# A change to a kernel

A Trainium2 kernel in raw Bass. Each change is traced through the code before it is run; then its result is given, and at the end why.

## The inputs

From the reference program:

~~~python
D_MODEL = 1024
BATCH = 1
SEQ = 128
DEPTH = 2
DEC_BATCH = 1
DEC_SEQ = 2048
PAST_LEN = 256
GRID_W = 64
N_MIXERS = 2
N_ATTN_LAYERS = (DEPTH + 1) // 2
N_MLSTM_LAYERS = DEPTH // 2
HEAD_DIM = 64
N_HEADS = D_MODEL // HEAD_DIM
N_KV_HEADS = N_HEADS // 4
GROUP = N_HEADS // N_KV_HEADS
WINDOW = 128
QBLK = 128
KWIN = QBLK + 2 * WINDOW
ROPE_BASE = 10000.0
ATTN_Q_DIM = N_HEADS * HEAD_DIM
ATTN_KV_DIM = N_KV_HEADS * HEAD_DIM
ATTN_IN_DIM = 2 * ATTN_Q_DIM + 2 * ATTN_KV_DIM
M_HEADS = 8
M_HD = D_MODEL // M_HEADS
M_DIM = M_HEADS * M_HD
M_CHUNK = 64
M_IN_DIM = 5 * M_DIM + 4 * M_HEADS
EPS = 1e-6
kernel_name = 'hybrid_dit_swa_mlstm_step'
_drawn_inputs = setup_inputs
def setup_inputs(seed: int = 0) -> dict:
    key = jax.random.key(seed)
    ks = jax.random.split(key, 24)
    def nrm(k, shape, s):
        return s * jax.random.normal(k, shape, dtype=jnp.float32)
    D = D_MODEL
    i_bias = nrm(ks[19], (N_MLSTM_LAYERS, 2, M_HEADS), 0.1)
    f_bias = 3.0 + nrm(ks[20], (N_MLSTM_LAYERS, 2, M_HEADS), 0.5)
    b_gates = jnp.stack([i_bias[:, 0], f_bias[:, 0], i_bias[:, 1], f_bias[:, 1]], axis=1).reshape(N_MLSTM_LAYERS, 4 * M_HEADS)
    return {
        'x_prompt': nrm(ks[0], (BATCH, SEQ, D), 1.0),
        'x_sample': nrm(ks[1], (DEC_BATCH, DEC_SEQ, D), 1.0),
        'cache_k': nrm(ks[2], (DEC_BATCH, N_ATTN_LAYERS, PAST_LEN, N_KV_HEADS, HEAD_DIM), 1.0),
        'cache_v': nrm(ks[3], (DEC_BATCH, N_ATTN_LAYERS, PAST_LEN, N_KV_HEADS, HEAD_DIM), 1.0),
        'state_C': nrm(ks[4], (DEC_BATCH, N_MLSTM_LAYERS, 2, M_HEADS, M_HD, M_HD), 0.5),
        'state_n': nrm(ks[5], (DEC_BATCH, N_MLSTM_LAYERS, 2, M_HEADS, M_HD), 0.5),
        'state_m': nrm(ks[6], (DEC_BATCH, N_MLSTM_LAYERS, 2, M_HEADS), 0.5),
        'c': nrm(ks[7], (DEC_BATCH, D), 1.0),
        'c_ctx': nrm(ks[8], (D,), 1.0),
        'attn_norm_w': 1.0 + nrm(ks[9], (N_ATTN_LAYERS, D), 0.02),
        'attn_ada_w': nrm(ks[10], (N_ATTN_LAYERS, D, 3 * D), 0.5 * D ** -0.5),
        'attn_ada_b': nrm(ks[11], (N_ATTN_LAYERS, 3 * D), 0.02),
        'attn_w_in': nrm(ks[12], (N_ATTN_LAYERS, D, ATTN_IN_DIM), D ** -0.5),
        'attn_sink': nrm(ks[13], (N_ATTN_LAYERS, N_HEADS), 0.5),
        'attn_w_out': nrm(ks[14], (N_ATTN_LAYERS, ATTN_Q_DIM, D), ATTN_Q_DIM ** -0.5),
        'mlstm_norm_w': 1.0 + nrm(ks[15], (N_MLSTM_LAYERS, D), 0.02),
        'mlstm_ada_w': nrm(ks[16], (N_MLSTM_LAYERS, D, 3 * D), 0.5 * D ** -0.5),
        'mlstm_ada_b': nrm(ks[17], (N_MLSTM_LAYERS, 3 * D), 0.02),
        'mlstm_w_in': nrm(ks[18], (N_MLSTM_LAYERS, D, M_IN_DIM), D ** -0.5),
        'mlstm_b_gates': b_gates,
        'mlstm_w_out': nrm(ks[21], (N_MLSTM_LAYERS, M_DIM, D), M_DIM ** -0.5),
        'final_norm_w': 1.0 + nrm(ks[22], (D,), 0.02),
    }
def setup_inputs(seed=0):
    import zlib
    import numpy as np
    out = dict(_drawn_inputs(seed))
    spreads = {}
    factors = {'state_m': 11.548,
     'attn_norm_w': 2.898,
     'attn_sink': 64.0,
     'final_norm_w': 21.443,
     'cache_k': 8.0,
     'cache_v': 8.0,
     'state_C': 3.294,
     'state_n': 3.922}
    for name, (base, spread) in spreads.items():
        noise = np.random.default_rng([zlib.crc32(name.encode()), seed]).standard_normal(out[name].shape)
        drawn = base * np.exp(spread * noise) if base else spread * noise
        out[name] = __import__('jax').numpy.asarray(drawn.astype(out[name].dtype))
    for name, factor in factors.items():
        out[name] = (out[name] * factor).astype(out[name].dtype)
    return out
~~~

## The kernel

This version passes the check below. Parts that the changes do not touch are left out, as marked.

~~~python
import math
from contextlib import ExitStack
import concourse.bass as bass
from concourse import mybir
F32 = mybir.dt.float32
F32R = mybir.dt.float32r
BF16 = mybir.dt.bfloat16
ALU = mybir.AluOpType
ACT = mybir.ActivationFunctionType
AX = mybir.AxisListType
ds = bass.ds
P = 128
D = 1024
KT = D // P
SAMPLE = 2048
NS = SAMPLE // P
CTX = NS
NT = NS + 1
T = NT * P
PAST = 256
HD = 64
NKV = 4
NHEAD = 16
MH = 8
MHD = 128
EPS = 1e-6
BIG = 1.0e30
GROUPS = [(0, 4), (4, 8), (8, 11), (11, 14), (14, 17)]
NG = len(GROUPS)
KLAT = PAST
# ... lines 31 to 48 left out
def all_heads(eng, n, body):
    with eng.Fori(0, n - 1) as h:
        body(h, False)
    body(n - 1, True)
def at(n):
    return n + 1
def settle(E, eng):
    eng.sem_inc(E.s_tick, 1)
def phase_pre(E):
    nc = E.nc
    with ExitStack() as ctx:
        sb = lambda n, s, d=F32: ctx.enter_context(nc.sbuf_tensor(n, s, d))
        sem = lambda n: E.semaphore(n)
        s_ident, s_vecrows, s_wmask, s_cond, s_bias = (sem(x) for x in (
            "ident_loaded", "vec_rows_loaded", "window_mask_loaded", "cond_loaded", "bias_rows_loaded"))
        s_raw, s_whi, s_wlo = (sem(x) for x in ("first_w_loaded", "first_w_hi", "first_w_lo"))
# ... lines 65 to 80 left out
        rows = [E.arena[:, 7, j * 512:(j + 1) * 512] for j in range(2)]
# ... lines 82 to 103 left out
        with nc.Block() as block:
# ... lines 105 to 168 left out
                def load(n):
                    act.dma_start(xb[n % NX][:, :], x_src(n)).then_inc(s_x[n % NX], 16)
# ... lines 171 to 294 left out
            def _(pe):
# ... lines 296 to 319 left out
                def transposes(n):
# ... lines 321 to 325 left out
                    for k in range(KT):
                        last = pe.matmul(hbank[n % 2][k // 4][:, (k % 4) * P:(k % 4 + 1) * P],
# ... lines 328 to 359 left out
class Projection:
    def __init__(self, E, ctx, tag, blocks_per_iter, buffers=None):
        nc = E.nc
        self.E, self.B = E, blocks_per_iter
        sb = lambda n, s, d=F32: ctx.enter_context(nc.sbuf_tensor(f"{tag}_{n}", s, d))
        sem = lambda n: E.semaphore(f"{tag}_{n}")
        self.raw, self.hi, self.lo = buffers or (
            sb("w_raw", [P, KT, P]), sb("w_hi", [P, KT, P], F32R), sb("w_lo", [P, KT, P], F32R))
        self.s_raw = sem("w_loaded")
# ... lines 369 to 371 left out
        self.s_unit = sem("unit_done")
    def sp_load(self, sp, n, pieces):
        sp.wait_ge(self.s_lo, at(n * 2))
        settle(self.E, sp)
        for c0, src in pieces:
            w = src.shape[-1]
            sp.dma_start(self.raw[:, :, c0:c0 + w], src).then_inc(self.s_raw, 16)
    def pool_hi(self, pool, n, loads):
        pool.wait_ge(self.s_raw, at(loads * 16))
        for half in range(2):
            if half == 0:
                pool.wait_ge(self.s_used, at(n))
            else:
                pool.wait_ge(self.s_unit, at(n * NG))
            settle(self.E, pool)
            k = slice(4 * half, 4 * half + 4)
            pool.tensor_copy(self.hi[:, k, :], self.raw[:, k, :]).then_inc(self.s_hi, 1)
    def act_hi(self, act, n, loads):
        act.wait_ge(self.s_raw, at(loads * 16))
        for half in range(2):
            if half == 0:
                act.wait_ge(self.s_used, at(n))
            else:
                act.wait_ge(self.s_unit, at(n * NG))
            k = slice(4 * half, 4 * half + 4)
            act.copy(self.hi[:, k, :], self.raw[:, k, :]).then_inc(self.s_hi, 1)
    def dve_lo(self, dve, n):
        for half in range(2):
            dve.wait_ge(self.s_hi, at(n * 2 + half + 1))
            k = slice(4 * half, 4 * half + 4)
# ... lines 402 to 412 stand in the diff
            pe.matmul(out, self.hi[:, k, :], E.h_lo[:, k, tok], start=False, stop=False)
# ... lines 414 to 420 stand in the diff
def phase_attn(E):
    nc = E.nc
    SWAP = [(p + 16) % 32 for p in range(32)]
    with ExitStack() as ctx:
        sb = lambda n, s, d=F32: ctx.enter_context(nc.sbuf_tensor(n, s, d))
        sem = lambda n: E.semaphore(n)
# ... lines 427 to 429 left out
        gT = sb("gT", [P, T])
# ... lines 431 to 435 left out
        gth = prob[0:2]
# ... lines 437 to 448 left out
        J = Projection(E, ctx, "attn", 5, E.first_w)
# ... lines 450 to 456 left out
        (s_S, s_nk, s_nm, s_p, s_pT, s_pTA, s_pTB, s_pv, s_sarg, s_es, s_den, s_rd, s_rs, s_gr, s_og, s_ogst) = (
            sem(x) for x in ("scores", "head_sinks", "neg_max", "probs", "probs_turned", "probsT_first_ready",
                             "probsT_second_ready", "pv_done", "sink_minus_max", "sink_exp", "denominator", "recip_den", "recip_spread",
                             "gate_over_den", "o_gated", "o_stored"))
        w_in = E.a["attn_w_in"][0].rearrange("(k p) m -> p k m", p=P)
        NU = 2 * NT
        kinds = ["kv", "q", "g", "q", "g"]
# ... lines 464 to 467 left out
        def value_tiles(b):
            if b == CTX:
                return [VT_REQ]
            return [0, 1] + [VT_LAT + b + x for x in (-1, 0, 1) if 0 <= b + x < NS]
# ... lines 472 to 476 left out
        def lat_ctx(g):
            t0, t1 = GROUPS[g]
# ... lines 479 to 481 left out
        with nc.Block() as block:
            @block.sync
            def _(sp):
                sp.dma_start(sink[:, :], E.a["attn_sink"].partition_broadcast(P)).then_inc(s_const, 16)
                sp.sem_inc(J.s_raw, 32)
                def head(kv, last):
# ... lines 488 to 491 left out
                    for m, kind in enumerate(kinds):
# ... lines 493 to 502 left out
                        if kind != "g":
                            for g in range(NG):
                                t0, wl, wc = lat_ctx(g)
# ... lines 506 to 534 left out
            def _(pool):
                pool.sem_inc(J.s_hi, 2)
                def head(kv, last):
                    rope = 0
                    for m, kind in enumerate(kinds):
                        if kind == "g":
                            if m < 4:
                                J.pool_hi(pool, kv * 5 + m + 1, kv * 6 + m + 3)
                            bbase = kv * (2 * NT) + (m // 2 - 1) * NT
                            for b in range(NT):
                                pool.wait_ge(s_rd, at(bbase + b + 1))
                                pool.wait_ge(s_pv, at(bbase + (b - 1 if b >= 2 else 0)))
                                settle(E, pool)
                                pool.tensor_copy(rspr[:, b % 2, :, :], rden[:, b % 2, :].unsqueeze(2).to_broadcast([P, 2, HD])).then_inc(s_rs, 1)
                            if m == 4 and not last:
                                J.pool_hi(pool, kv * 5 + 5, kv * 6 + 8)
                            continue
                        rows, dst, off = (HD, kT, KLAT) if kind == "kv" else (P, qT, 0)
                        for g in range(NG):
                            t0, wl, wc = lat_ctx(g)
                            b = rope % 2
                            if g == NG - 1:
                                J.pool_hi(pool, kv * 5 + m + 1, kv * 6 + m + 3)
                            pool.wait_ge(s_shuf, at(kv * ROPES + rope + 1))
                            pool.wait_ge(s_cos, at(kv * ROPES + rope + 1))
                            prod = pool.tensor_tensor(shuf[b][0:rows, 0:wl], shuf[b][0:rows, 0:wl],
                                                      cs[b][0:rows, 1, 0:wl], ALU.mult)
                            prod.then_inc(s_sin, 1)
                            pool.wait_ge(s_sin, at(kv * ROPES + rope + 1))
                            o = dst[0:rows, off + t0:off + t0 + wl]
                            pool.tensor_tensor(o, o, shuf[b][0:rows, 0:wl], ALU.add).then_inc(s_rope, 1)
                            rope += 1
# ... lines 567 to 749 left out
            def _(pe):
                with pe.Fori(0, NKV) as kv:
                    for m, kind in enumerate(kinds):
# ... lines 753 to 787 left out
                        def scores(b):
                            if b >= 1:
                                pe.wait_ge(s_nm, at(base + 2 * b))
                            rows = [slice(HD * hh, HD * hh + HD) for hh in range(2)]
# ... lines 792 to 797 left out
                            k0, k1 = KLAT + max(b - 1, 0) * P, KLAT + min(b + 2, NS) * P
# ... lines 799 to 832 left out
def phase_out0(E):
    nc = E.nc
    with ExitStack() as ctx:
        sb = lambda n, s, d=F32: ctx.enter_context(nc.sbuf_tensor(f"{n}_out0", s, d))
        sem = lambda n: E.semaphore(f"{n}_out0")
# ... lines 838 to 851 left out
        s_unit, s_nat, s_flat, s_chunks, s_consts, s_m0, s_causal, s_rows = (sem(x) for x in (
            "gate_unit", "gates_biased", "gates_stored", "gate_chunks_loaded", "gate_constants", "m0_loaded",
            "causal_loaded", "gate_rows_stored"))
        s_raw, s_khi, s_klo = (sem(x) for x in ("first_w_loaded", "first_w_hi", "first_w_lo"))
# ... lines 856 to 861 left out
        s_og = [sem(f"og_loaded{j}") for j in range(2)]
        s_x = [sem(f"x_loaded{j}") for j in range(2)]
        s_st = [sem(f"stored{j}") for j in range(2)]
# ... lines 865 to 873 left out
        m_in = E.a["mlstm_w_in"][0].rearrange("(k p) m -> p k m", p=P)
        with nc.Block() as block:
            @block.sync
            def _(sp):
# ... lines 878 to 882 left out
                def load_x(n):
                    if n >= 2:
                        sp.wait_ge(s_xn, n - 1)
                        sp.wait_ge(s_st[n % 2], 16 * (n // 2))
                    sp.dma_start(xb[n % 2][:, :], E.a["x_prompt"][0] if n == CTX else E.x_tile(n)).then_inc(s_x[n % 2], 16)
                sp.dma_start(gw_raw.rearrange("p (k m) -> p k m", k=KT), m_in[:, :, 5 * D:5 * D + 4 * MH]).then_inc(s_gw, 16)
# ... lines 889 to 892 left out
                with nc.allow_non_contiguous_dma(reason="bias column"):
                    sp.dma_start(gbias[:, :], E.a["mlstm_b_gates"].rearrange("a m -> m a")).then_inc(s_gbias, 16)
                for n in range(1, NT):
                    load_og(n)
                    load_x(n)
# ... lines 898 to 904 stand in the diff
                for g, (t0, t1) in enumerate(GROUPS):
                    a, z = t0 * P, min(t1, NS) * P
                    sp.wait_ge(s_nat, g + 1)
                    sp.dma_start(E.gate_dram[:, a:z], L.nat[:, a:z]).then_inc(s_flat, 16)
                    if t1 > NS:
# ... lines 910 to 962 left out
            def _(act):
                def modulate(n):
                    act.wait_ge(s_tp, n + 1)
                    for k in range(4):
                        last = act.activation(modulated(n, k, k + 1), hbank[n % 2][0][:, k * P:(k + 1) * P].unsqueeze(1), ACT.Identity,
                                              bias=E.hshift[:, 1, cond_of(n), k:k + 1],
                                              scale=E.hscale[:, 1, cond_of(n), k:k + 1])
                    last.then_inc(s_ha, 1)
                def biased(g):
                    t0, t1 = GROUPS[g]
                    act.wait_ge(s_unit, g + 1)
                    act.wait_ge(s_gbias, 16)
                    act.activation(L.nat[:, t0 * P:t1 * P], E.bank[GATE_BANK[g]][0:4 * MH, 0:(t1 - t0) * P], ACT.Identity,
                                   bias=gbias[:, 0:1]).then_inc(s_nat, 1)
# ... lines 977 to 994 left out
            def _(dve):
# ... lines 996 to 998 left out
                def modulate(n):
                    dve.wait_ge(s_tp, n + 1)
                    for k in range(4, KT):
                        last = dve.tensor_scalar(modulated(n, k, k + 1), hbank[n % 2][1][:, (k - 4) * P:(k - 3) * P].unsqueeze(1),
# ... lines 1003 to 1098 left out
U_COL, WK_COL, EM_COL = 0, 1, 2
# ... lines 1100 to 1102 left out
class GateTiles:
    def __init__(self, E, where):
        self.E = E
# ... lines 1106 to 1110 left out
        sem = lambda n: E.semaphore(f"gt_{n}")
        self.nat = tile("nat", [4 * MH, T])
        self.G, self.Gc = tile("G", [P, 4, P]), tile("Gc", [MH, 4, P])
        self.lf, self.b, self.U, self.R, self.EM, self.WK = (tile(n, [P, 2 * P]) for n in ("lf", "b", "U", "R", "EM", "WK"))
        self.lfc, self.bc, self.Uc, self.Rc, self.EMc, self.WKc = (
            tile(n, [MH, 2 * P]) for n in ("lfc", "bc", "Uc", "Rc", "EMc", "WKc"))
        self.MW, self.MWc = tile("MW", [P, 4, P]), tile("MWc", [MH, 4, P])
        ones, zeros, rev = (tile(n, [P, P]) for n in ("ones", "zeros", "rev"))
        self.ones, self.zeros, self.rev = ones[:, :], zeros[:, :], rev
        self.S0, self.S1, self.O = (tile(n, [1, 2 * MH, NS + 2]) for n in ("S0", "S1", "O"))
        self.entry_row, self.last_row, self.dec_row = (tile(n, [1, 2, MH, NS]) for n in ("entry_row", "last_row", "dec_row"))
        self.entry, self.last, self.nlast = (tile(n, [P, 8]) for n in ("entry", "last", "nlast"))
# ... lines 1123 to 1164 left out
        E = self.E
# ... lines 1166 to 1172 left out
        part = lambda t, x: t[:, :, :].rearrange("p (d x) t -> p d x t", x=2)[:, :, x, :]
        ends = slice(P - 1, P + 1)
        sets = ((P, self.G, self.lf, self.b, self.U, self.R), (MH, self.Gc, self.lfc, self.bc, self.Uc, self.Rc))
        for n, (rows, G, lf, b, U, R) in enumerate(sets):
# ... lines 1177 to 1180 left out
        for rows, G, lf, b, U, R in sets:
# ... lines 1182 to 1184 left out
        for rows, G, lf, b, U, R in sets:
            dve.tensor_tensor(pair(U), part(G, 0), pair(b), ALU.subtract).then_inc(self.s_U, 1)
        for n, (rows, G, lf, b, U, R) in enumerate(sets):
# ... lines 1188 to 1199 left out
        rows = E.bank[2][0:1, :].rearrange("p (x y c) -> p x y c", x=2, c=NS)
# ... lines 1201 to 1224 left out
        for q, bank in ((U_COL, 4), (WK_COL, 5), (EM_COL, 0)):
# ... lines 1226 to 1236 left out
        E = self.E
# ... lines 1238 to 1269 left out
class FinalOutput:
    def __init__(self, E):
        self.E = E
        sem = lambda n: E.semaphore(f"{n}_out1")
# ... lines 1274 to 1293 left out
        self.s_og = [sem(f"og_loaded{j}") for j in range(3)]
        self.s_x = [sem(f"x_loaded{j}") for j in range(3)]
        self.s_st = [sem(f"stored{j}") for j in range(2)]
# ... lines 1297 to 1299 left out
        with self.E.nc.allow_non_contiguous_dma(reason="512-byte rows"):
# ... lines 1301 to 1306 left out
        E = self.E
# ... lines 1308 to 1345 left out
        E = self.E
# ... lines 1347 to 1359 left out
        E = self.E
# ... lines 1361 to 1395 left out
        E = self.E
# ... lines 1397 to 1410 left out
def phase_mlstm(E):
    nc = E.nc
    NB = 5
    E1 = MHD + 1
    with ExitStack() as ctx:
        sb = lambda n, s, d=F32: ctx.enter_context(nc.sbuf_tensor(f"m_{n}", s, d))
        sem = lambda n: E.semaphore(f"m_{n}")
        kT, qT, gT = sb("kT", [P, T]), sb("qT", [P, T]), sb("gT", [P, T])
        v1 = sb("v1", [P, NT, E1])
        CC = sb("states", [P, 2, NS + 1, E1])
# ... lines 1421 to 1437 stand in the diff
        (s_E, s_qw, s_W, s_S, s_P, s_num, s_den, s_rec, s_part, s_hm, s_hT, s_og, s_ogst) = (sem(x) for x in (
            "exponent", "q_weighted", "weights", "scores", "products", "num_done", "den", "recip", "part",
# ... lines 1440 to 1450 stand in the diff
        F = FinalOutput(E)
        s_oga = E.semaphore("m_last_head_stored")
        EARLY = 12
# ... lines 1454 to 1479 stand in the diff
                            sp.wait_ge(J.s_unit, at(MH * NU - 4))
# ... lines 1481 to 1486 stand in the diff
                        sp.dma_start(bc[x][:, :, :].rearrange("p q t -> p (q t)"), row.partition_broadcast(P)).then_inc(s_bc[x], 16)
                        if last and c >= NB:
                            F.sp_early(sp, c - NB)
                    first = EARLY * P if last else 0
                    if last:
                        sp.wait_ge(s_og, at(h * NT + EARLY))
                        sp.dma_start(E.ogT_dram[h, :, 0:first], gT[:, 0:first]).then_inc(s_oga, 16)
                        sp.wait_ge(s_oga, 16)
                        for n in range(3):
                            F.load_og(sp, n, KT - 1, KT)
                    sp.wait_ge(s_og, at(h * NT + NT))
                    settle(E, sp)
                    sp.dma_start(E.ogT_dram[ds(h, 1), :, first:T].rearrange("a p t -> (a p) t"), gT[:, first:T]).then_inc(s_ogst, 16)
                all_heads(sp, MH, head)
                sp.wait_ge(s_ogst, at(16 * MH))
                sp.wait_ge(s_cst, at(64 * MH))
                F.sp_late(sp)
            @block.gpsimd
# ... lines 1505 to 1538 stand in the diff
                            act.activation(gT[:, tok], src, ACT.Tanh, scale=0.5).then_inc(s_relA, 1)
# ... lines 1540 to 1559 stand in the diff
                                if c < CTX:
                                    dst = bass.AP(tensor=CC[:, :, :, :].tensor, offset=(c + 1) * E1,
                                                  ap=[[2 * (NS + 1) * E1, P], [NS * E1, 2], [1, E1]])
                                else:
# ... lines 1564 to 1602 stand in the diff
                                                     ALU.add, ALU.mult).then_inc(s_gd, 1)
                            dve.wait_ge(s_gd, at(h * NG + g + 1))
                            dve.scalar_tensor_tensor(gT[:, tok], gT[:, tok], 1.0, gth[:, 0:w],
                                                     ALU.add, ALU.mult).then_inc(s_relD, 1)
                        for s in (2 * i, 2 * i + 1):
                            if s < NT:
                                dve.wait_ge(s_kT, at(h * NT + s + 1))
                                dve.wait_ge(s_kv, at(h * NT + max(s - 1, 0)))
                                keys = E.bank[4 + s % 2][:, 0:P].unsqueeze(1).to_broadcast([P, 2, P])
                                weights = hc[:, s, WK_COL, :].unsqueeze(2).to_broadcast([P, 2, P])
                                dve.tensor_tensor(kw[s % 2][:, :, :], keys, weights, ALU.mult).then_inc(s_kw, 1)
                        for c in (2 * i - 3, 2 * i - 2):
                            if 0 <= c < NS - 1:
                                dve.wait_ge(s_kvb, at(h * NT + c + 1))
                                dve.wait_ge(s_cf, at(h * (NS - 1) + c))
                                dve.scalar_tensor_tensor(CC[:, 0, c + 1, :], CC[:, 0, c, :], dech[:, 0, c:c + 1],
                                                         CC[:, 0, c + 1, :], ALU.mult, ALU.add).then_inc(s_cf, 1)
                        if i == 9:
                            dve.wait_ge(s_kvb, at(h * NT + NS))
                            for n, c in enumerate(range(NS - 1, 0, -1)):
# ... lines 1623 to 1631 stand in the diff
                            x = bc[s % NB][:, 0:2, :]
                            S = E.bank[s % 2][:, 0:P].unsqueeze(1).to_broadcast([P, 2, P])
                            dve.tensor_tensor(x, S, x, ALU.mult).then_inc(s_P, 1)
                        c = s - 1
                        if 0 <= c < NT:
                            num = num_bank(c)[:, 0:2 * E1].rearrange("p (d e) -> p d e", d=2)
                            dve.wait_ge(s_num, at(h * NT + c + 1))
                            floor = hc[:, c, EM_COL, :].unsqueeze(2)
                            d = den[c % 2][:, :].unsqueeze(2)
                            dve.scalar_tensor_tensor(d, num[:, :, MHD:E1], -1.0, floor, ALU.mult, ALU.max).then_inc(s_den, 1)
                            dve.wait_ge(s_den, at(h * (2 * NT) + 2 * c + 1))
                            dve.tensor_tensor(d, num[:, :, MHD:E1], d, ALU.max).then_inc(s_den, 1)
                            dve.wait_ge(s_den, at(h * (2 * NT) + 2 * c + 2))
                            dve.wait_ge(s_hm, at(h * NT + max(c - 1, 0)))
                            dve.reciprocal(rec[c % 2][:, :], den[c % 2][:, :]).then_inc(s_rec, 1)
                        c = s - 2
# ... lines 1648 to 1687 stand in the diff
                                pe.wait_ge(s_kw, at(h * NT + s - 1))
                            pe.transpose(E.bank[4 + s % 2][:, 0:P], kT[:, s * P:(s + 1) * P], E.ident[:, :]).then_inc(s_kT, 1)
                        c = s - 1
                        if 0 <= c < NT:
                            pe.wait_ge(s_kw, at(h * NT + c + 1))
                            if c >= 2:
                                pe.wait_ge(s_kvb, at(h * NT + c - 1))
                            for d in range(2):
# ... lines 1696 to 1715 stand in the diff
                            pe.wait_ge(s_qw, at(h * NT + c + 1))
# ... lines 1717 to 1726 stand in the diff
                                                skip_group_check=True)
                                if c < CTX:
# ... lines 1729 to 1740 stand in the diff
    E.nc, E.a = nc, a
    (E.out_prompt, E.out_sample, new_k, new_v, E.new_C, E.new_n, E.new_m) = outs
    E.out_prompt = E.out_prompt[0]
    E.out_sample = E.out_sample[0]
    E.new_k = new_k[0, 0].rearrange("s h d -> s (h d)")
    E.new_v = new_v[0, 0].rearrange("s h d -> s (h d)")
    E.cache_v = a["cache_v"][0, 0].rearrange("(t p) h d -> p t (h d)", p=P)
    E.x_tile = lambda n: a["x_sample"][0, ds(n * P, P), :] if not isinstance(n, int) else a["x_sample"][0, n * P:(n + 1) * P, :]
    dram = lambda n, s: nc.dram_tensor(n, s, F32, kind="Internal").ap()
    E.gates_dram = dram("gate_rows", [2, 2, D])
    E.ckt_dram = dram("cached_keys_turned", [P, NKV * PAST])
    E.ogT_dram = dram("gated_output", [KT, P, T])
    E.x1_dram = dram("layer0_output", [T, D])
    E.gate_dram = dram("gates_by_token", [4 * MH, SAMPLE])
    E.gate_ctx_dram = dram("gates_by_token_ctx", [4 * MH, P])
    E.rows_lat = dram("gate_rows_mlstm", [MH * NS, 4, P])
    E.rows_ctx = dram("gate_rows_mlstm_ctx", [MH, 4, P])
    with ExitStack() as ctx:
        sb = lambda n, s, d=F32: ctx.enter_context(nc.sbuf_tensor(n, s, d))
        E.s_tick = ctx.enter_context(nc.semaphore("tick"))
# ... lines 1761 to 1764 left out
        E.semaphore = semaphore
# ... lines 1766 to 1769 left out
        E.start_at_one = start_at_one
# ... lines 1771 to 1776 left out
        E.PS = ctx.enter_context(nc.psum_tensor("psum", [P, 8, 512], F32))
        E.bank = [E.PS[:, b, :] for b in range(8)]
        E.ident = sb("ident", [P, P])
        E.eps = sb("eps", [P, 1])
        E.one = sb("one", [P, 1])
        E.hscale = sb("hscale", [P, 2, 2, KT])
        E.hshift = sb("hshift", [P, 2, 2, KT])
# ... lines 1784 to 1849 left out
~~~

## The check

Each version is built for the chip and then run in the instruction-level simulator with its race detector on. The run must end, and the outputs must be finite and agree with the reference within bounds. A version can fail by a data race, a semaphore race, a deadlock, NaN or inf, wrong values, a read of memory that it has not written, or a refusal by the build. The simulator fills memory that was never written with NaN and refuses most reads of bytes that still belong to an earlier tile. The race detector takes semaphore waits and drains, with what follows from them, as order. Queue order serves between TensorE's matmuls and transposes, except in the row-tile case below; on another engine it does not order a compute instruction's write after an earlier compute instruction's read, whatever the distance. It also counts as data races, when nothing orders them, two engines on one PSUM bank and 32-partition quadrant, reads included; two matmuls from different row tiles of one tiling mode into one bank and quadrant; and two Pool instructions in which different Q7 cores both read or both write the same 16 partitions, the cores being counted from each operand's start partition. A wait on an engine's compute instruction covers its earlier compute instructions. Most reads of SBUF or PSUM bytes last written under another tensor's name are refused, padding included.

## Change 1, to the kernel above

~~~diff
--- before.py
+++ after.py
@@ -402,11 +402,13 @@
             dve.tensor_tensor(self.lo[:, k, :], self.raw[:, k, :], self.hi[:, k, :],
                               ALU.subtract).then_inc(self.s_lo, 1)
     def pe_unit(self, pe, n, g, bank):
+        self.pe_slices(pe, n, g, bank, 0, KT)
+    def pe_slices(self, pe, n, g, bank, k0, k1):
         E = self.E
         t0, t1 = GROUPS[g]
         tok = slice(t0 * P, t1 * P)
         out = bank[:, 0:(t1 - t0) * P]
-        for k in range(KT):
+        for k in range(k0, k1):
             if g == 0 and k % 4 == 0:
                 pe.wait_ge(self.s_lo, at(n * 2 + k // 4 + 1))
             pe.matmul(out, self.lo[:, k, :], E.h_hi[:, k, tok], start=(k == 0), stop=False)
@@ -414,7 +416,8 @@
             ins = pe.matmul(out, self.hi[:, k, :], E.h_hi[:, k, tok], start=False, stop=(k == KT - 1))
             if g == NG - 1 and k == 3:
                 ins.then_inc(self.s_used, 1)
-        ins.then_inc(self.s_unit, 1)
+        if k1 == KT:
+            ins.then_inc(self.s_unit, 1)
 def attn_kv_columns(E, kv):
     w_in = E.a["attn_w_in"][0].rearrange("(k p) m -> p k m", p=P)
     return [(0, w_in[:, :, ds(kv * HD + 2 * D, HD)]), (HD, w_in[:, :, ds(kv * HD + (2 * D + NKV * HD), HD)])]
@@ -898,7 +901,7 @@
                 sp.wait_ge(s_t, NS)
                 sp.dma_start(gbc[:, :], E.gates_dram[0, 1:2, :].partition_broadcast(P)).then_inc(s_g, 16)
                 sp.wait_ge(s_y, NT)
-                sp.dma_start(E.first_m[0][:, :, :], m_in[:, :, D:D + P]).then_inc(s_raw, 16)
+                sp.dma_start(E.first_m[0][:, :, :], m_in[:, :, 2 * D:2 * D + P]).then_inc(s_raw, 16)
                 sp.dma_start(E.causal[:, :, :], E.a["causal_mask"]).then_inc(s_causal, 16)
                 with nc.allow_non_contiguous_dma(reason="stabilisers"):
                     sp.dma_start(L.S0[:, :, 1:2], E.a["state_m"].rearrange("a b d (h c) -> (a b) (d h) c", c=1)).then_inc(s_m0, 16)
@@ -1421,17 +1424,17 @@
         cout = sb("cout", [P, 2, E1])
         gth = sb("gth", [P, 512])
         kw = [gth[:, j * 2 * MHD:(j + 1) * 2 * MHD].rearrange("p (d k) -> p d k", d=2) for j in range(2)]
+        vt = [sb("vT", [P, 512]), gth]
         bc = [sb(f"bc{x}", [P, 4, P]) for x in range(NB)]
         hc = sb("hc", [P, NT, 3, 2])
         dech = sb("dech", [P, 2, NS])
         den = [sb(f"den{j}", [P, 2]) for j in range(2)]
         rec = [sb(f"rec{j}", [P, 2]) for j in range(2)]
-        part = [sb(f"part{j}", [P, MHD]) for j in range(2)]
-        hm = [sb(f"hm{j}", [P, MHD]) for j in range(2)]
+        hm = [sb(f"hm{j}", [P, MHD]) for j in range(3)]
         J = Projection(E, ctx, "mlstm", 5, E.first_m)
-        (s_ones, s_relA, s_relD, s_vT, s_v1, s_hc, s_st, s_kT, s_kw, s_kv, s_cf, s_kvb, s_rev, s_cst,
+        (s_ones, s_relA, s_relD, s_vev, s_vT, s_v1, s_hc, s_st, s_kT, s_kw, s_kv, s_cf, s_kvb, s_rev, s_cst,
          s_gth, s_gd) = (sem(x) for x in (
-            "ones", "bank_free_act", "bank_free_dve", "v_turned", "v_stored", "head_columns", "state_loaded",
+            "ones", "bank_free_act", "bank_free_dve", "v_columns", "v_turned", "v_stored", "head_columns", "state_loaded",
             "k_turned", "weighted_keys", "kv_products", "forward_state", "kv_stored",
             "backward_state", "state_stored", "gate_tanh", "gate_steps"))
         s_bc = [sem(f"rows_loaded{x}") for x in range(NB)]
@@ -1440,11 +1443,15 @@
             "h_ready", "h_turned", "gated", "stored"))
         w_in = E.a["mlstm_w_in"][0].rearrange("(k p) m -> p k m", p=P)
         COL = {"k": D, "v": 2 * D, "q": 0, "o": 3 * D, "g": 4 * D}
-        kinds = ["k", "v", "q", "o", "g"]
+        kinds = ["k", "q", "o", "g"]
+        NM = 4 * NG
         NU = 5 * NG
-        VG = [(0, 4), (4, 8), (8, 12), (12, 16), (16, 17)]
-        VB = [4, 5, 6, 7, 4]
-        num_bank = lambda c: E.bank[(2, 3, 6, 7)[c % 4]]
+        NA = 3 * NG
+        STEPS = NT + 3
+        num_bank = lambda c: E.bank[(2, 3, 6)[c % 3]]
+        turned = E.bank[4][:, 0:P]
+        value_bank = lambda g: E.bank[(5, 7)[g % 2]]
+        opening_bank = lambda g: E.bank[(5, 7, 2, 3, 5)[g]]
         def span(g):
             return slice(GROUPS[g][0] * P, GROUPS[g][1] * P), (GROUPS[g][1] - GROUPS[g][0]) * P
         E.start_at_one()
@@ -1454,26 +1461,26 @@
         with nc.Block() as block:
             @block.sync
             def _(sp):
+                def load(n, kind, h):
+                    J.sp_load(sp, n, [(0, w_in[:, :, ds(h * P + COL[kind], P)])])
                 sp.sem_inc(J.s_raw, 16)
+                load(1, "k", 0)
                 def head(h, last):
-                    def load(m):
-                        J.sp_load(sp, h * 5 + m, [(0, w_in[:, :, ds(h * P + COL[kinds[m]], P)])])
-                    load(1)
+                    load(h * 5 + 2, "q", h)
                     sp.wait_ge(s_num, at(h * NT))
                     settle(E, sp)
                     with nc.allow_non_contiguous_dma(reason="normaliser columns"):
                         for d, slot in ((0, 0), (1, NS)):
                             sp.dma_start(CC[:, d, slot, 0:MHD], E.a["state_C"][0, 0, d, ds(h, 1)].rearrange("a d e -> d (a e)")).then_inc(s_st, 16)
                             sp.dma_start(CC[:, d, slot, MHD:E1], E.a["state_n"][0, 0, d, ds(h, 1)].rearrange("a d -> d a")).then_inc(s_st, 16)
-                    for m in (2, 3, 4):
-                        load(m)
+                    load(h * 5 + 3, "o", h)
+                    load(h * 5 + 4, "g", h)
                     with nc.allow_non_contiguous_dma(reason="normaliser columns"):
                         sp.wait_ge(s_kvb, at(h * NT + NT))
                         settle(E, sp)
                         for d in range(2):
                             sp.dma_start(E.new_C[0, 0, d, ds(h, 1)].rearrange("a d e -> d (a e)"), cout[:, d, 0:MHD]).then_inc(s_cst, 16)
                             sp.dma_start(E.new_n[0, 0, d, ds(h, 1)].rearrange("a d -> d a"), cout[:, d, MHD:E1]).then_inc(s_cst, 16)
-                    J.sp_load(sp, h * 5 + 5, [(0, w_in[:, :, ds(h * P + (D + P), P)])])
                     for c in range(NT):
                         x = c % NB
                         if last and c == NB:
@@ -1481,6 +1488,10 @@
                             F.sp_weights(sp)
                             sp.wait_ge(J.s_unit, at(MH * NU))
                             sp.wait_ge(s_ogst, at(16 * (MH - 1)))
+                        if not last and c == NB:
+                            load(h * 5 + 5, "v", h + 1)
+                        if not last and c == NB + 3:
+                            load(h * 5 + 6, "k", h + 1)
                         sp.wait_ge(s_num, at(h * NT + max(c - NB + 1, 0)))
                         settle(E, sp)
                         row = (E.rows_ctx[ds(h, 1)] if c == CTX else E.rows_lat[ds(h * NS + c, 1)]).rearrange("a q t -> a (q t)")
@@ -1505,34 +1516,56 @@
             def _(pool):
                 pool.memset(v1[:, :, MHD:E1], 1.0).then_inc(s_ones, 1)
                 pool.sem_inc(J.s_hi, 2)
-                with pool.Fori(0, MH) as h:
-                    pool.wait_ge(s_og, at(h * NT))
-                    settle(E, pool)
-                    pool.tensor_copy(hc[:, :, :, :], E.cols[:, ds(h, 1), :, :, :].rearrange("p a c q d -> p (a c) q d")).then_inc(s_hc, 1)
-                    pool.tensor_copy(dech[:, :, :], E.decay[:, :, ds(h, 1), :].rearrange("p d a c -> p d (a c)")).then_inc(s_hc, 1)
-                    for m in range(1, 5):
-                        J.pool_hi(pool, h * 5 + m, h * 5 + m + 1)
-                    for c in range(NT):
+                J.pool_hi(pool, 1, 2)
+                def head(h, last):
+                    def rows(c):
                         x = c % NB
                         per = -((x - NT) // NB)
                         pool.wait_ge(s_bc[x], at(h * (16 * per) + 16 * (c // NB + 1)))
                         pool.tensor_tensor(bc[x][:, 0:2, :], bc[x][:, 0:2, :], E.causal[:, :, :], ALU.add).then_inc(s_E, 1)
                         q = qT[:, c * P:(c + 1) * P].unsqueeze(1).to_broadcast([P, 2, P])
                         pool.tensor_tensor(bc[x][:, 2:4, :], bc[x][:, 2:4, :], q, ALU.mult).then_inc(s_qw, 1)
+                    pool.wait_ge(s_og, at(h * NT))
+                    settle(E, pool)
+                    pool.tensor_copy(hc[:, :, :, :], E.cols[:, ds(h, 1), :, :, :].rearrange("p a c q d -> p (a c) q d")).then_inc(s_hc, 1)
+                    pool.tensor_copy(dech[:, :, :], E.decay[:, :, ds(h, 1), :].rearrange("p d a c -> p d (a c)")).then_inc(s_hc, 1)
+                    for m in range(1, 4):
+                        J.pool_hi(pool, h * 5 + 1 + m, h * 5 + 2 + m)
+                    for c in range(NB - 1):
+                        rows(c)
+                    if not last:
+                        J.pool_hi(pool, h * 5 + 5, h * 5 + 6)
+                    for c in range(NB - 1, NT):
+                        rows(c)
+                    if not last:
+                        J.pool_hi(pool, h * 5 + 6, h * 5 + 7)
+                all_heads(pool, MH, head)
                 pool.wait_ge(J.s_unit, at(MH * NU))
                 F.pool(pool)
             @block.scalar
             def _(act):
-                with act.Fori(0, MH) as h:
+                def value_columns(h, g, bank, done):
+                    w = span(g)[1]
+                    act.wait_ge(J.s_unit, at(done))
+                    if g >= 2:
+                        act.wait_ge(s_vT, at(h * NG + g - 1))
+                    act.copy(vt[g % 2][:, 0:w], bank[:, 0:w]).then_inc(s_vev, 1)
+                def value_tiles(h, g, bank):
+                    t0, t1 = GROUPS[g]
+                    act.wait_ge(s_vT, at(h * NG + g + 1))
+                    act.copy(v1[:, t0:t1, 0:MHD], bank[:, 0:(t1 - t0) * P].rearrange("p (c e) -> p c e", e=P)).then_inc(s_v1, 1)
+                value_columns(0, 0, opening_bank(0), 1)
+                for g in range(1, NG):
+                    value_columns(0, g, opening_bank(g), g + 1)
+                    value_tiles(0, g - 1, opening_bank(g - 1))
+                def head(h, last):
                     def evac(u):
                         m, g = u // NG, u % NG
                         tok, w = span(g)
-                        act.wait_ge(J.s_unit, at(h * NU + u + 1))
+                        act.wait_ge(J.s_unit, at(h * NU + NG + u + 1))
                         src = E.bank[u % 4][:, 0:w]
                         if kinds[m] == "k":
                             act.activation(kT[:, tok], src, ACT.Copy, scale=MHD ** -0.5).then_inc(s_relA, 1)
-                        elif kinds[m] == "v":
-                            act.copy(gT[:, tok], src).then_inc(s_relA, 1)
                         elif kinds[m] == "q":
                             act.copy(qT[:, tok], src).then_inc(s_relA, 1)
                         elif kinds[m] == "o":
@@ -1540,20 +1573,28 @@
                         else:
                             act.wait_ge(s_relD, at(h * NG + g))
                             act.activation(gth[:, 0:w], src, ACT.Tanh, scale=0.5).then_inc(s_gth, 1)
+                    def decay_weights(c):
+                        act.wait_ge(s_E, at(h * NT + c + 1))
+                        for d in range(2):
+                            x = bc[c % NB][:, d, :]
+                            ins = act.activation(x, x, ACT.Exp, bias=hc[:, c, U_COL, d:d + 1], scale=-1.0)
+                        ins.then_inc(s_W, 1)
                     act.wait_ge(s_S, at(h * NT))
-                    for u in range(NG):
+                    evac(0)
+                    value_tiles(h, NG - 1, value_bank(NG - 1))
+                    for u in range(1, NG):
                         evac(u)
-                    act.wait_ge(s_ogst, at(h * 16))
-                    for u in range(NG, 2 * NG):
-                        evac(u)
-                    act.wait_ge(s_num, at(h * NT))
-                    for r, (a, z) in enumerate(VG):
-                        act.wait_ge(s_vT, at(h * 5 + r + 1))
-                        act.copy(v1[:, a:z, 0:MHD], E.bank[VB[r]][:, 0:(z - a) * P].rearrange("p (c e) -> p c e", e=P)).then_inc(s_v1, 1)
                     act.wait_ge(s_qw, at(h * NT))
                     act.wait_ge(s_hc, at(h * 2 + 2))
-                    for i in range(3 * NG):
-                        evac(2 * NG + i)
+                    for i in range(NA):
+                        if i == 2 * NG:
+                            act.wait_ge(s_kw, at(h * NT + NT))
+                        if i == NG:
+                            act.wait_ge(s_ogst, at(h * 16))
+                        if i == NA - 1:
+                            decay_weights(0)
+                            decay_weights(1)
+                        evac(NG + i)
                         for c in (2 * i - 1, 2 * i):
                             if 0 <= c < NT:
                                 act.wait_ge(s_kv, at(h * NT + c + 1))
@@ -1564,39 +1605,41 @@
                                     act.wait_ge(s_cst, at(h * 64))
                                     dst = cout[:, :, :]
                                 act.copy(dst, E.bank[6 + c % 2][:, 0:2 * E1].rearrange("p (d e) -> p d e", d=2)).then_inc(s_kvb, 1)
-                    def decay_weights(c):
-                        act.wait_ge(s_E, at(h * NT + c + 1))
-                        for d in range(2):
-                            x = bc[c % NB][:, d, :]
-                            ins = act.activation(x, x, ACT.Exp, bias=hc[:, c, U_COL, d:d + 1], scale=-1.0)
-                        ins.then_inc(s_W, 1)
-                    decay_weights(0)
-                    for s in range(NT + 1):
-                        if s + 1 < NT:
+                    for s in range(STEPS):
+                        if 1 <= s and s + 1 < NT:
                             decay_weights(s + 1)
-                        if s == 8:
-                            J.act_hi(act, h * 5 + 5, h * 5 + 6)
+                        if not last and s >= 4 and s % 4 == 0:
+                            if s == 8:
+                                act.wait_ge(s_relD, at(h * NG + NG))
+                            value_columns(h + 1, s // 4 - 1, value_bank(s // 4 - 1), h * NU + NU + s // 4)
+                        if not last and s >= 6 and s % 4 == 2:
+                            g = s // 4 - 1
+                            act.wait_ge(s_num, at(h * NT + GROUPS[g][1]))
+                            value_tiles(h + 1, g, value_bank(g))
                         c = s - 1
-                        if c >= 0:
+                        if 0 <= c < NT:
                             act.wait_ge(s_rec, at(h * NT + c + 1))
-                            act.wait_ge(s_hm, at(h * NT + max(c - 1, 0)))
-                            act.activation(part[c % 2][:, :], num_bank(c)[:, 0:MHD], ACT.Copy,
+                            act.wait_ge(s_hT, at(h * NT + max(c - 2, 0)))
+                            act.activation(hm[c % 3][:, :], num_bank(c)[:, 0:MHD], ACT.Copy,
                                            scale=rec[c % 2][:, 0:1]).then_inc(s_part, 1)
+                    if not last:
+                        value_columns(h + 1, NG - 1, value_bank(NG - 1), h * NU + NU + NG)
+                all_heads(act, MH, head)
                 F.act(act)
             @block.vector
             def _(dve):
                 dve.sem_inc(J.s_lo, 2)
-                with dve.Fori(0, MH) as h:
-                    J.dve_lo(dve, h * 5 + 1)
+                J.dve_lo(dve, 1)
+                def head(h, last):
                     J.dve_lo(dve, h * 5 + 2)
                     dve.wait_ge(s_hc, at(h * 2 + 2))
                     dve.wait_ge(s_st, at(h * 64 + 64))
-                    for i in range(3 * NG):
-                        u = 2 * NG + i
+                    for i in range(NA):
+                        u = NG + i
                         m, g = u // NG, u % NG
-                        if g == NG - 1 and m < 4:
-                            J.dve_lo(dve, h * 5 + m + 1)
-                        if m == 4:
+                        if g == NG - 1 and not (last and m == 3):
+                            J.dve_lo(dve, h * 5 + 2 + m)
+                        if m == 3:
                             tok, w = span(g)
                             dve.wait_ge(s_gth, at(h * NG + g + 1))
                             dve.scalar_tensor_tensor(gth[:, 0:w], gth[:, 0:w], 1.0, E.bank[u % 4][:, 0:w],
@@ -1623,9 +1666,7 @@
                                 dve.wait_ge(s_rev, at(h * (NS - 1) + n))
                                 dve.scalar_tensor_tensor(CC[:, 1, c, :], CC[:, 1, c + 1, :], dech[:, 1, n:n + 1],
                                                          CC[:, 1, c, :], ALU.mult, ALU.add).then_inc(s_rev, 1)
-                    for s in range(NT + 3):
-                        if s == 12:
-                            J.dve_lo(dve, h * 5 + 5)
+                    for s in range(STEPS):
                         if s < NT:
                             dve.wait_ge(s_S, at(h * NT + s + 1))
                             dve.wait_ge(s_W, at(h * NT + s + 1))
@@ -1648,40 +1689,45 @@
                         if 0 <= c < NT:
                             num = num_bank(c)[:, 0:2 * E1].rearrange("p (d e) -> p d e", d=2)
                             dve.wait_ge(s_part, at(h * NT + c + 1))
-                            dve.wait_ge(s_hT, at(h * NT + max(c - 1, 0)))
-                            dve.scalar_tensor_tensor(hm[c % 2][:, :], num[:, 1, 0:MHD], rec[c % 2][:, 1:2],
-                                                     part[c % 2][:, :], ALU.mult, ALU.add).then_inc(s_hm, 1)
+                            dve.scalar_tensor_tensor(hm[c % 3][:, :], num[:, 1, 0:MHD], rec[c % 2][:, 1:2],
+                                                     hm[c % 3][:, :], ALU.mult, ALU.add).then_inc(s_hm, 1)
                         c = s - 3
                         if c >= 0:
                             dve.wait_ge(s_hT, at(h * NT + c + 1))
                             gtile = gT[:, c * P:(c + 1) * P]
-                            dve.scalar_tensor_tensor(gtile, E.bank[4 + c % 2][:, 0:P], 0.25, gtile,
+                            dve.scalar_tensor_tensor(gtile, turned, 0.25, gtile,
                                                      ALU.mult, ALU.mult).then_inc(s_og, 1)
+                    if not last:
+                        J.dve_lo(dve, h * 5 + 6)
+                all_heads(dve, MH, head)
                 F.dve(dve)
             @block.tensor
             def _(pe):
+                def value_turn(h, g, bank):
+                    t0, t1 = GROUPS[g]
+                    pe.wait_ge(s_vev, at(h * NG + g + 1))
+                    for t in range(t1 - t0):
+                        ins = pe.transpose(bank[:, t * P:(t + 1) * P], vt[g % 2][:, t * P:(t + 1) * P], E.ident[:, :])
+                    ins.then_inc(s_vT, 1)
                 pe.wait_ge(s_ones, at(1))
-                with pe.Fori(0, MH) as h:
+                for g in range(NG):
+                    if g == NG - 1:
+                        pe.wait_ge(s_v1, at(1))
+                    J.pe_unit(pe, 0, g, opening_bank(g))
+                    if g >= 1:
+                        value_turn(0, g - 1, opening_bank(g - 1))
+                def head(h, last):
                     def unit(u):
-                        if u < 2:
+                        if u == 0:
                             pe.wait_ge(s_P, at(h * NT))
-                        elif u < 4:
+                        elif u == 2:
                             pe.wait_ge(s_hm, at(h * NT))
-                        elif u - 4 < 4 * NG:
-                            pe.wait_ge(s_relA, at(h * (4 * NG) + u - 3))
-                        else:
-                            pe.wait_ge(s_relD, at(h * NG + u - 3 - 4 * NG))
-                        J.pe_unit(pe, h * 5 + u // NG, u % NG, E.bank[u % 4])
-                    for u in range(2 * NG):
-                        unit(u)
-                    pe.wait_ge(s_relA, at(h * (4 * NG) + 2 * NG))
-                    pe.wait_ge(s_og, at(h * NT))
-                    for r, (a, z) in enumerate(VG):
-                        if r == 4:
-                            pe.wait_ge(s_v1, at(h * 5 + 1))
-                        for t in range(a, z):
-                            ins = pe.transpose(E.bank[VB[r]][:, (t - a) * P:(t - a + 1) * P], gT[:, t * P:(t + 1) * P], E.ident[:, :])
-                        ins.then_inc(s_vT, 1)
+                            pe.wait_ge(s_v1, at(h * NG + NG - 1))
+                        elif 4 <= u < 4 + NA:
+                            pe.wait_ge(s_relA, at(h * NA + u - 3))
+                        elif u >= 4:
+                            pe.wait_ge(s_relD, at(h * NG + u - 3 - NA))
+                        J.pe_unit(pe, h * 5 + 1 + u // NG, u % NG, E.bank[u % 4])
                     def key_step(s):
                         if s < NT:
                             if s >= 2:
@@ -1696,20 +1742,42 @@
                                 ins = pe.matmul(E.bank[6 + c % 2][:, d * E1:(d + 1) * E1], kw[c % 2][:, d, :],
                                                 v1[:, c, :], start=True, stop=True, skip_group_check=True)
                             ins.then_inc(s_kv, 1)
-                    for i in range(3 * NG):
-                        unit(2 * NG + i)
+                    def ahead(i):
+                        if last:
+                            return
+                        g, k = i // KT, i % KT
+                        if k == 0:
+                            if g == 0:
+                                pe.wait_ge(s_kw, at(h * NT + NT))
+                            elif g == 1:
+                                pe.wait_ge(s_kvb, at(h * NT + NT))
+                            else:
+                                pe.wait_ge(s_v1, at((h + 1) * NG + g - 1))
+                        J.pe_slices(pe, h * 5 + 5, g, value_bank(g), k, k + 1)
+                    unit(0)
+                    value_turn(h, NG - 1, value_bank(NG - 1))
+                    for u in range(1, NG):
+                        unit(u)
+                    pe.wait_ge(s_relA, at(h * NA + NG))
+                    pe.wait_ge(s_og, at(h * NT))
+                    for i in range(NA):
+                        unit(NG + i)
                         if i == 0:
-                            pe.wait_ge(s_v1, at(h * 5 + 5))
+                            pe.wait_ge(s_v1, at(h * NG + NG))
                         key_step(2 * i)
                         key_step(2 * i + 1)
-                    pe.wait_ge(s_relA, at(h * (4 * NG) + 4 * NG))
-                    pe.wait_ge(s_relD, at(h * NG + NG))
-                    for s in range(NT + 3):
+                    pe.wait_ge(s_relA, at(h * NA + NA))
+                    for s in range(STEPS):
                         if s < NT:
-                            if s >= 2:
+                            if s == 0:
+                                pe.wait_ge(s_relD, at(h * NG + 2))
+                            elif s == 1:
+                                pe.wait_ge(s_relD, at(h * NG + 3))
+                            else:
                                 pe.wait_ge(s_P, at(h * NT + s - 1))
                             tok = slice(s * P, (s + 1) * P)
                             pe.matmul(E.bank[s % 2][:, 0:P], kT[:, tok], qT[:, tok], start=True, stop=True).then_inc(s_S, 1)
+                        ahead(2 * s)
                         c = s - 1
                         if 0 <= c < NT:
                             pe.wait_ge(s_P, at(h * NT + c + 1))
@@ -1717,10 +1785,11 @@
                             if c == 0:
                                 pe.wait_ge(s_cf, at(h * (NS - 1) + NS - 1))
                                 pe.wait_ge(s_rev, at(h * (NS - 1) + NS - 1))
+                                pe.wait_ge(s_relD, at(h * NG + NG))
                             if c == 2:
                                 pe.wait_ge(s_kvb, at(h * NT + NT))
-                            if c >= 4:
-                                pe.wait_ge(s_hm, at(h * NT + c - 3))
+                            if c >= 3:
+                                pe.wait_ge(s_hm, at(h * NT + c - 2))
                             for d in range(2):
                                 out = num_bank(c)[:, d * E1:(d + 1) * E1]
                                 ins = pe.matmul(out, bc[c % NB][:, d, :], v1[:, c, :], start=True, stop=(c == CTX),
@@ -1729,12 +1798,16 @@
                                     ins = pe.matmul(out, bc[c % NB][:, 2 + d, :], CC[:, d, c + d, :], start=False, stop=True,
                                                     skip_group_check=True)
                             ins.then_inc(s_num, 1)
+                        ahead(2 * s + 1)
                         c = s - 3
                         if c >= 0:
                             pe.wait_ge(s_hm, at(h * NT + c + 1))
-                            if c >= 2:
-                                pe.wait_ge(s_og, at(h * NT + c - 1))
-                            pe.transpose(E.bank[4 + c % 2][:, 0:P], hm[c % 2][:, :], E.ident[:, :]).then_inc(s_hT, 1)
+                            if c >= 1:
+                                pe.wait_ge(s_og, at(h * NT + c))
+                            pe.transpose(turned, hm[c % 3][:, :], E.ident[:, :]).then_inc(s_hT, 1)
+                        if not last and s >= 5 and s % 4 == 1:
+                            value_turn(h + 1, s // 4 - 1, value_bank(s // 4 - 1))
+                all_heads(pe, MH, head)
                 F.pe(pe)
 def build(nc, a, outs):
     E = Env()
~~~

### Trace

1. The hunks in order.
- `pe_unit` becomes `pe_slices(k0, k1)`, with `s_unit` raised only when `k1 == KT`.
- In `phase_out0` the first mLSTM weight becomes column `2 * D` (v of head 0).
- Buffers: `part` goes, `hm` grows to 3, `vt = [vT, gth]` is new, and `s_vev` is new.
- `kinds` loses "v"; `num_bank` cycles over 2, 3, 6; `turned` is bank 4; value banks are 5 and 7; opening banks are 5, 7, 2, 3, 5.
- SP: loads reordered, v and k of the next head loaded at c == 5 and c == 8.
- Pool: the `rows` helper, hi-splits moved.
- ACT: value columns and tiles, decay weights earlier, `part` written into `hm`.
- DVE: lo-splits moved, in-place `hm`, `turned`.
- PE: `value_turn`, `ahead`, new waits.

2. Weight numbering. Unit weights are n = 5h (v), 5h+1 k, 5h+2 q, 5h+3 o, 5h+4 g. SP loads: 1 before the loop, then 2, 3, 4 per head, then 5h+5 and 5h+6. In program order SP reaches load(5h+2) next. `sp_load` waits `s_lo >= at(2n)`; `dve.sem_inc(J.s_lo, 2)` stands for n = 0, so load 1 waits for 2 plus the starting one. It is met.
Pool: `J.pool_hi(pool, 1, 2)`, in the head m=1..3 gives (5h+2, 5h+3), (5h+3, 5h+4), (5h+4, 5h+5), then (5h+5, 5h+6), (5h+6, 5h+7). Loads equal n+1 each time, with `sp.sem_inc(J.s_raw, 16)` for n = 0. The counts agree.
DVE lo: 1; in the head 5h+2; then `g == NG - 1`, u = NG+i, m = 1, 2, 3 gives 5h+3, 5h+4, 5h+5; at the end 5h+6. All consecutive. For `last`, m=3 and the final one are skipped.

3. Is the lo buffer protected? `dve_lo` waits only on `s_hi`, and hi half 0 waits `s_used >= at(n)`, half 1 `s_unit >= at(n*NG)`. `s_used` rises at g == NG-1, k == 3 in every weight; with `pe_slices(k, k+1)` the line is inside the loop, so it rises at k=3 in slices too. Hi half 0 of weight n thus waits for n weights' use. Lo follows. Closed. `s_unit` after v is 5h·5+5, consistent with NU = 25.
Pool settles before `hi`; the `raw` WAR against SP is by `s_lo`.

4. Is there a cycle over the lo of 5h+5? DVE executes `dve_lo(5h+5)` at i = 14 (u = 19, m = 3, g = 4), before the steps. It needs `s_hi` for 5h+5: Pool does that after `rows(0..3)`, which needs bc loads 0..3, and SP's load of "v" h+1.
SP issues that load at `c == NB` = 5, inside the c loop, before row 5. SP at c = 0..4 waits `s_num >= at(h*NT + max(c - 4, 0))`, which is h·NT for c = 0..4; at c = 5 the load precedes `s_num` h·NT+1. So rows 0..4 go and the v load goes, provided `s_lo >= at(2(5h+5))`, which needs lo(5h+4), done at i = 9. SP also waited `s_kvb >= at(h*NT+NT)` before the c loop.

5. Where does `s_kvb` reach NT? ACT writes it in the A loop: c in (2i-1, 2i), i to 14 covers 27, 28; c = 16 at i = 8. So SP gets past at i = 8 of ACT. ACT at i = 8 evacuates unit 13, m = 2 (o). DVE at i = 14: before it, DVE i = 9 does the backward scan after `s_kvb` NS. DVE at i = 14 blocks in `dve_lo(5h+5)` before processing unit 19's gate. That needs: SP row loads 0..3 (`s_bc`), Pool rows 0..3, v load, hi half 0 (`s_used >= at(5h+5)`) and hi half 1 (`s_unit >= at((5h+5)*NG)`).
`s_used` 5h+5 counts weights 0..5h+4: the g weight's g == 4, k == 3, which is unit 19. `s_unit` to 25h+25 needs unit 19 done. Can PE reach unit 19 without DVE's i = 14? u = 19 is `elif u >= 4` with `4 + NA` = 19, so `s_relD >= h*NG + 19 - 3 - 15` = h·NG+1: bank 3 (19 % 4) last used by unit 15, the first g unit (g index 0), DVE i = 10. Met. The other PE waits at i ≤ 14: `s_relA` for units 5 to 18, `s_lo` at g == 0, `s_v1` at i = 0, and those of key_step. Met, so unit 19 runs with lo(5h+4), ready.

6. Does Pool get there? Its m = 1..3 hi-splits: (5h+4) needs `s_unit` (5h+4)·5. Then `rows(c)` waits `s_bc`, writes `bc`, reads `qT`; the qT completion is implied by hi(5h+4) half 0, whose `s_used` at(5h+4) covers the o weight's last unit k 3, unit 14; PE unit 14 waited relA h·15+11, so evac 10, all q (5..9). Also it settles on the `s_used` wait. Fine.
ACT: at `i == NA - 1` it does `decay_weights(0)` and `(1)` before `evac(19)`; these wait `s_E` for rows 0, 1, which Pool does before hi(5h+5). Pool rows 0, 1 do not wait for unit 19. No cycle.
ACT decay reads `hc`; it waits `s_hc` already. Step counts: decay 0, 1 here, then s from 1 with s+1 = 2..16: 17 in all. Good.

7. `evac` of g units: `s_relD >= at(h*NG + g)` protects `gth` from overwrite. The gate `gth` also aliases `kw`: ACT waits `s_kw >= h·NT+NT` at i = 2·NG. But `kw` is read by PE: `s_kv` must cover the last kv matmul; the ACT loop at i = 8 waits `s_kv` NT for c = 16. Covered. `s_kw` NT at i = 10: DVE writes s = 16 at i = 8. Met, since DVE's i = 9 waits for `s_kvb` only and i = 10's tanh follows.

8. `vt[1]` = gth for value columns g = 1, 3. Before head 0: ACT `value_columns(0, 1)`, PE turns it, and `kw` in DVE i = 0 writes gth. Does that follow PE's read of `vt[1]` for g = 3? DVE waits `s_kT` for head h s = 0: PE's transpose after the turns in order; turn g = 3 precedes head 0. Closed by `dve.wait_ge(s_kT, ...)`.
In the steps: g = 1 at s = 8 waits `s_relD` full; DVE reads of gth are done, and the DVE steps do not use gth. Next head's `kw` follows `s_kT` too. `vt[0]` for g ≥ 2 waits `s_vT` h·NG+g-1, so turn g-2 is done; for g = 0 the prior turn, g = 4 of the previous head, is at PE after `unit(0)`. ACT has waited `s_vT` in `value_tiles(h, 4)`. Closed. vt[1] at g = 1: prior turn g = 3, waited for in `value_tiles(h, 3)`.

9. Value banks. Opening: bank 5 for g = 0 and 4; turn 0 writes bank 5 after `s_vev` 1, `value_tiles(0,0)` reads it and raises `s_v1` 1; PE waits that before unit g = 4. g = 4's turn is in the head: `value_turn(h, 4, value_bank(4))` = bank 5. It matches. Unit 0 uses bank 0; units 2, 3 use banks 2, 3, which the opening used for g = 2, 3; `pe.wait_ge(s_v1, at(h*NG + NG - 1))` = 4 tiles. Closed.
Bank 7 (g = 1) before key_step's bank 7: `s_v1` 2 precedes. Bank 5 in key_step (kT, s odd): s = 1 at i = 0, after `s_v1` NG. Closed. Bank 4 for s = 0 likewise; previous `turned` is guarded by `pe.wait_ge(s_og, at(h*NT))`.

10. `ahead(i)`, i = 0..39, STEPS = 20, so 40 slices = 5×8. g = 0 at i = 0..7, s = 0..3; bank 5 needs kT reads done: `s_kw` NT. g = 1, i = 8 (s = 4): bank 7, `s_kvb` NT. g = 2, i = 16 (s = 8): `s_v1` (h+1)·NG+1, tile 0 of h+1. g = 3, s = 12: tile 1. g = 4, s = 16: tile 2, bank 5.
The group stays open in bank 5 or 7 while other matmuls use other banks; `first_mm` clears one bank only. Ordinary.

11. Turn timing. PE value_turn at s = 5, 9, 13, 17 for g = 0..3; slices end at s = 3, 7, 11, 15. ACT `value_columns(h+1, s//4-1)` at s = 4, 8, 12, 16 for g = 0..3, waiting `s_unit` h·25+25+s//4 plus one base: 25(h+1)+1. Counts agree. ACT tiles at s = 6, 10, 14, 18. Tile 0 at s = 6 waits `s_num >= h·NT + 4`: v1[0:4] is read by num c = 0..3. PE num c = 3 is at s = 4. g = 1: 8, c = 7 at s = 8; g = 2: 11; g = 3: 14, PE s = 14.
PE at s = 8 needs tile 0 at ACT s = 6; ACT s = 6 needs decay 7, `s_rec` c = 5, `s_vT` from PE s = 5. PE gets to s = 7 or so meanwhile. ACT at s = 6 handles the tile before c = 5; earlier at s = 5 it waits `s_rec` c = 4, from PE s = 5. No cycle.
ACT s = 10 needs turn at PE s = 9; PE s = 12 needs tile at ACT s = 10, while PE s = 11 needs hm c = 8 from ACT s = 9. Fine. PE s = 16 needs ACT s = 14, whose turn is PE s = 13. Fine.

12. Decay chain. ACT at s does decay s+1, needing `s_E` and bc row s+1, SP's c = s+1 waiting `s_num` c-4 = s-3. At c == 8, SP `load(k)` waits `s_lo` for 5h+5: done at DVE i = 14. Raw is free. Fine. Pool hi(5h+6) follows all rows; `s_used` needs slice g = 4, k 3, PE s = 17; Pool is after rows, nothing blocks. DVE lo at the end. PE next `unit(0)` waits `s_lo`. No cycle.
At the last step value_columns(h+1, 4) waits `s_unit` (h+1)·25+5, PE s = 19. Met.

13. Is the first DVE `dve_lo(5h+2)` in the head possible? Hi needs the k weight's units; ACT evacuates them. `act.wait_ge(s_S, at(h*NT))`, then `evac(0)`, then `value_tiles(h, 4)` needs the PE turn after unit 0, ordered. ACT evac writes kT; the previous head's last score is covered by `s_S`. `value_tiles(h,4)` writes v1 14..16: read by the previous num through c = 16; no `s_num` wait stands there. ACT reached `s_part` c = 16 through `s_rec`, which follows `s_num`. Also `s_vT` follows in PE order. Closed.

14. hm ring of 3. ACT writes `hm[c % 3]` after `s_hT` c-2, meaning transposes 0..c-3 are done. DVE updates in place after `s_part`; PE reads after `s_hm`. Closed. `rec[c%2]`: DVE's write of c waits `s_hm` c-1, covering DVE's own read of c-2. ACT's read of c-2 precedes via `s_part`.
num banks: `c >= 3` waits `s_hm` c-2. Bank 2/3/6 first use: c = 0 waits `s_relD` all, c = 2 waits `s_kvb`. Bank 6 is free of slices. DVE's den and ACT's part touch the same bank, ordered by `s_rec` then `s_part`. DVE den of c+1 is in the next bank, c in the third; distinct.
Scores s = 0 in bank 0: units 16 (g = 1) in bank 0, `s_relD` +2; s = 1 in bank 1, unit 17, +3. Closed. Units 18, 19 are banks 2, 3.

15. Next head's units 0 to 3: u = 0 waits `s_P`; u = 2 `s_hm`. Unit 4 waits relA h·15+1. `num` bank 6 to key_step bank 6: `s_hm`. gT writes by `evac` o: ACT waits `s_ogst`; SP's store follows `s_og`. qT writes in head h+1: readers PE by `s_S`, Pool by `s_qw >= h·NT`. kT readers: key transposes precede.
`v1` last head: `F` starts after, with banks by unseen lines; F.sp_early reads under `J.s_unit` 8·25. SP's `wait_ge(J.s_unit, at(MH * NU - 4))` sits in left-out lines; it is count 196, the last weight's first unit, consistent with v's removal of no count.

16. CC: SP loads slots 0 and NS after `s_num` h·NT; kvb copy of c writes slots c+1 and NS-1-c... ACT has passed `s_rec` of the previous head, ordering WAR. CC load was ordered before; unchanged. `hc` is overwritten by Pool after `s_og`; ACT's decay reads precede through `s_W`, `s_P`.

17. First weight: its hi/lo are made in `phase_out0` from `first_m[0]`, now v columns. The size is the same. Space falls by one 128-column tile and rises by a 512-column `vT`: 2 KiB less 1 KiB plus 512 B, about 1.5 KiB. The total cannot be formed.

18. The forecast: nothing found. Riskiest is ACT's tile into `v1[:, t0:t1]` for head h+1 during head h's steps; `act.wait_ge(s_num, at(h * NT + GROUPS[g][1]))` closes it. Remaining risk lies in left-out lines and in SBUF space.

Verdict before the run: it passes the check (chance of passing: 76 in 100).

### Result

The version passed the check. It also gave the right result on a Trainium2 chip.

## Why change 1 passed

A near version failed with a data race:

~~~text
PsumBankConflict: PSUM bank conflict (core 0): PE WRITE(psum) and the earlier DVE READ(psum) both use PSUM bank 4, partitions 0-31, and nothing orders them: the earlier instruction is DVE instruction #2021 and engine PE is only synchronized with DVE instructions through #2020.
[cut]
~~~

From that version to this one:

~~~diff
--- before.py
+++ after.py
@@ -1450,5 +1450,5 @@
         STEPS = NT + 3
         num_bank = lambda c: E.bank[(2, 3, 6)[c % 3]]
-        turned_bank = lambda c: E.bank[4][:, (c % 2) * P:(c % 2 + 1) * P]
+        turned = E.bank[4][:, 0:P]
         value_bank = lambda g: E.bank[(5, 7)[g % 2]]
         opening_bank = lambda g: E.bank[(5, 7, 2, 3, 5)[g]]
@@ -1696,5 +1696,5 @@
                             dve.wait_ge(s_hT, at(h * NT + c + 1))
                             gtile = gT[:, c * P:(c + 1) * P]
-                            dve.scalar_tensor_tensor(gtile, turned_bank(c), 0.25, gtile,
+                            dve.scalar_tensor_tensor(gtile, turned, 0.25, gtile,
                                                      ALU.mult, ALU.mult).then_inc(s_og, 1)
                     if not last:
@@ -1803,7 +1803,7 @@
                         if c >= 0:
                             pe.wait_ge(s_hm, at(h * NT + c + 1))
-                            if c >= 2:
-                                pe.wait_ge(s_og, at(h * NT + c - 1))
-                            pe.transpose(turned_bank(c), hm[c % 3][:, :], E.ident[:, :]).then_inc(s_hT, 1)
+                            if c >= 1:
+                                pe.wait_ge(s_og, at(h * NT + c))
+                            pe.transpose(turned, hm[c % 3][:, :], E.ident[:, :]).then_inc(s_hT, 1)
                         if not last and s >= 5 and s % 4 == 1:
                             value_turn(h + 1, s // 4 - 1, value_bank(s // 4 - 1))
~~~

The easiest place to break is bank 4. It now takes every output transpose through `turned`, where the earlier kernel alternated `E.bank[4 + c % 2]`. There, `at(h * NT + c - 1)` sufficed: gate c-1 was read from the other bank.

With one bank, transpose c must follow DVE's read for gate c-1. `if c >= 1: pe.wait_ge(s_og, at(h * NT + c))` does that: gates 0 to c-1 are finished.

The near version put the two outputs in disjoint columns of bank 4 and kept the older wait, which covers gates 0 to c-2. Its message names a PE write and an earlier DVE read in bank 4. The likely pair is transpose c against gate c-1. In DVE's step c+2 the `hm` update of c, which PE waits for through `s_hm`, stands directly before the gate of c-1; that fits "only synchronized with DVE instructions through #2020" and read #2021.

The deciding rule is in the message and in the Trainium skill's PSUM page: two engines on one bank and quadrant collide even at disjoint columns. Order must go by bank and quadrant. The near version on a chip: not run.

The trace in hindsight. No step decided it: step 9 guards `turned` only at the head boundary, with `at(h*NT)`, and step 14 leaves out the per-tile `s_og` wait. The pass was forecast without closing the place where the near version broke.

Step 16 is false: "writes slots c+1 and NS-1-c". The offset is (c+1)*E1 and the direction step is NS*E1, while a direction holds NS+1 slots, so the second write is slot c of direction 1. Step 7 is wrong that "DVE's i = 9 waits for `s_kvb` only": there u = 14, so `dve_lo` of weight 5h+4 first waits for `s_hi`; the conclusion stands, since the last `kw` write is at i = 8. Step 15 is wrong that SP's `wait_ge(J.s_unit, at(MH * NU - 4))` sits in left-out lines: the line is printed in the kernel.

Steps 15 and 17 rested on left-out lines (final-output banks, SBUF total). The pass settles those doubts for this build and run.

To carry over. When alternating PSUM outputs are merged into one bank, recount each wait of the writer against the other engine's latest read of that bank, since disjoint columns give no protection.
